# A change to a kernel

A Trainium2 kernel in Tile for eight cores. Each change is traced through the code before it is run; then its result is given, and at the end why.

## The reference

~~~python
import jax, jax.numpy as jnp
from jax import lax
import numpy as np
D_MODEL = 1024
BATCH = 1
SEQ = 2048
DEPTH = 1
CHUNK = 64
Q_BLOCK = 128
NORM_EPS = 1e-6
MASK_VALUE = -1e30
TINY = 1e-30
MIX_WIDTH = D_MODEL
HGRN_HEADS = 4
HGRN_WIDTH = MIX_WIDTH // 4
HGRN_KEY_DIM = HGRN_WIDTH // HGRN_HEADS
HGRN_VAL_DIM = HGRN_WIDTH // HGRN_HEADS
POOL_WINDOWS = (2, 4, 8, 16)
POOL_GROUPS = len(POOL_WINDOWS)
POOL_WIDTH = MIX_WIDTH // 4
POOL_GROUP_DIM = POOL_WIDTH // POOL_GROUPS
FOX_HEADS = 8
FOX_WIDTH = MIX_WIDTH // 2
FOX_HEAD_DIM = FOX_WIDTH // FOX_HEADS
IN_WIDTHS = (HGRN_WIDTH, HGRN_WIDTH, HGRN_WIDTH, HGRN_WIDTH,
             POOL_WIDTH, POOL_WIDTH,
             FOX_WIDTH, FOX_WIDTH, FOX_WIDTH, FOX_WIDTH, FOX_HEADS)
IN_WIDTH = int(sum(IN_WIDTHS))
IN_SPLIT_POINTS = tuple(int(v) for v in np.cumsum(IN_WIDTHS)[:-1])
kernel_name = "hybrid_hgrn2_pool_fox_stream_encoder"
def _rmsnorm(x, g):
    xf = x.astype(jnp.float32)
    y = xf * lax.rsqrt(jnp.mean(xf * xf, axis=-1, keepdims=True) + NORM_EPS)
    return (y * g.astype(jnp.float32)).astype(x.dtype)
def _hgrn2_chunkwise(q, k, v, log_f):
    B, T, H, dk = q.shape
    dv = v.shape[-1]
    n = T // CHUNK
    def to_chunks(a):
        return a.astype(jnp.float32).reshape(B, n, CHUNK, H, a.shape[-1]).transpose(1, 0, 3, 2, 4)
    qc, kc, vc, gc = to_chunks(q), to_chunks(k), to_chunks(v), to_chunks(log_f)
    pos = jnp.arange(CHUNK)
    causal = (pos[:, None] >= pos[None, :])[:, :, None]
    causal_f = causal.astype(jnp.float32)
    def step(S, inp):
        qi, ki, vi, gi = inp
        b = jnp.cumsum(gi, axis=2)
        diff = b[:, :, :, None, :] - b[:, :, None, :, :]
        decay = jnp.exp(jnp.where(causal, diff, 0.0)) * causal_f
        attn = jnp.einsum('bhtd,bhsd,bhtsd->bhts', qi, ki, decay)
        o = (jnp.einsum('bhts,bhsv->bhtv', attn, vi)
             + jnp.einsum('bhtd,bhdv->bhtv', qi * jnp.exp(b), S))
        b_last = b[:, :, -1, :]
        S = (jnp.exp(b_last)[..., None] * S
             + jnp.einsum('bhsd,bhsv->bhdv', ki * jnp.exp(b_last[:, :, None, :] - b), vi))
        return S, o
    S0 = jnp.zeros((B, H, dk, dv), jnp.float32)
    _, o = lax.scan(step, S0, (qc, kc, vc, gc))
    return o.transpose(1, 0, 3, 2, 4).reshape(B, T, H, dv)
def _multiscale_pool(u):
    B, T, _ = u.shape
    uf = u.astype(jnp.float32).reshape(B, T, POOL_GROUPS, POOL_GROUP_DIM)
    cs = jnp.pad(jnp.cumsum(uf, axis=1), ((0, 0), (1, 0), (0, 0), (0, 0)))
    t = jnp.arange(T, dtype=jnp.float32)
    outs = []
    for g, w in enumerate(POOL_WINDOWS):
        c = cs[:, :, g]
        upper = c[:, 1:]
        lower = jnp.pad(c[:, :T + 1 - w], ((0, 0), (w - 1, 0), (0, 0)))
        count = jnp.minimum(t + 1.0, float(w))[None, :, None]
        outs.append((upper - lower) / count - uf[:, :, g])
    return jnp.stack(outs, axis=2)
def _forgetting_attention(q, k, v, log_f):
    B, T, H, D = q.shape
    c = jnp.cumsum(log_f, axis=1).transpose(0, 2, 1)
    scale = D ** -0.5
    outs = []
    for i in range(T // Q_BLOCK):
        q0, q1 = i * Q_BLOCK, (i + 1) * Q_BLOCK
        s = jnp.einsum('bqhd,bkhd->bhqk', q[:, q0:q1], k[:, :q1]).astype(jnp.float32) * scale
        mask = (q0 + jnp.arange(Q_BLOCK))[:, None] >= jnp.arange(q1)[None, :]
        bias = jnp.where(mask, c[:, :, q0:q1, None] - c[:, :, None, :q1], 0.0)
        p = jax.nn.softmax(jnp.where(mask, s + bias, MASK_VALUE), axis=-1)
        outs.append(jnp.einsum('bhqk,bkhd->bqhd', p.astype(v.dtype), v[:, :q1]))
    return jnp.concatenate(outs, axis=1)
def setup_float32(seed: int = 0) -> dict:
    key = jax.random.key(0)
    ks = jax.random.split(key, 11)
    f32 = jnp.float32
    x = jax.random.normal(ks[0], (BATCH, SEQ, D_MODEL), f32)
    lower_bounds = jax.random.normal(ks[1], (DEPTH, HGRN_WIDTH), f32)
    pre_norm_g = 1.0 + 0.05 * jax.random.normal(ks[2], (DEPTH, D_MODEL), f32)
    w_in = jax.random.normal(ks[3], (DEPTH, D_MODEL, IN_WIDTH), f32) * D_MODEL ** -0.5
    hgrn_norm_g = 1.0 + 0.05 * jax.random.normal(ks[4], (DEPTH, HGRN_WIDTH), f32)
    fox_f_bias = jax.random.uniform(ks[5], (DEPTH, FOX_HEADS), f32, minval=1.0, maxval=4.0)
    pool_w = jax.random.normal(ks[6], (DEPTH, POOL_GROUPS, POOL_GROUP_DIM, POOL_GROUP_DIM), f32) * POOL_GROUP_DIM ** -0.5
    pool_scale = jax.random.uniform(ks[7], (DEPTH, POOL_WIDTH), f32, minval=0.5, maxval=1.5)
    w_out = jax.random.normal(ks[8], (DEPTH, MIX_WIDTH, D_MODEL), f32) * MIX_WIDTH ** -0.5
    post_norm_g = 1.0 + 0.05 * jax.random.normal(ks[9], (DEPTH, D_MODEL), f32)
    return {"x": x, "lower_bounds": lower_bounds, "pre_norm_g": pre_norm_g, "w_in": w_in,
            "hgrn_norm_g": hgrn_norm_g, "fox_f_bias": fox_f_bias, "pool_w": pool_w,
            "pool_scale": pool_scale, "w_out": w_out, "post_norm_g": post_norm_g}
def reference_float32(x, lower_bounds, pre_norm_g, w_in, hgrn_norm_g, fox_f_bias, pool_w, pool_scale, w_out, post_norm_g):
    B, T, _ = x.shape
    p = jax.nn.softmax(lower_bounds.astype(jnp.float32), axis=0)
    lbs = jnp.cumsum(p, axis=0) - p[0]
    for l in range(DEPTH):
        h = _rmsnorm(x, pre_norm_g[l])
        proj = jnp.einsum('btd,de->bte', h, w_in[l])
        q_a, f_a, i_a, g_a, u_b, g_b, q_c, k_c, v_c, g_c, f_c = jnp.split(proj, IN_SPLIT_POINTS, axis=-1)
        lb = lbs[l]
        z = f_a.astype(jnp.float32)
        f_gate = lb + (1.0 - lb) * jax.nn.sigmoid(z)
        log_f_a = jnp.log(jnp.maximum(f_gate, TINY))
        k_a = (1.0 - lb) * jax.nn.sigmoid(-z)
        hshape = (B, T, HGRN_HEADS, HGRN_KEY_DIM)
        o_a = _hgrn2_chunkwise(jax.nn.silu(q_a).reshape(hshape), k_a.reshape(hshape),
                               i_a.reshape(B, T, HGRN_HEADS, HGRN_VAL_DIM), log_f_a.reshape(hshape))
        o_a = _rmsnorm(o_a, hgrn_norm_g[l].reshape(HGRN_HEADS, HGRN_VAL_DIM)).reshape(B, T, HGRN_WIDTH)
        o_a = o_a.astype(x.dtype) * jax.nn.silu(g_a)
        pooled = _multiscale_pool(u_b)
        o_b = jnp.einsum('btgc,gcd->btgd', pooled, pool_w[l].astype(jnp.float32)).reshape(B, T, POOL_WIDTH)
        o_b = (o_b * pool_scale[l].astype(jnp.float32)).astype(x.dtype) * jax.nn.silu(g_b)
        log_f_c = jax.nn.log_sigmoid((f_c + fox_f_bias[l]).astype(jnp.float32))
        fshape = (B, T, FOX_HEADS, FOX_HEAD_DIM)
        o_c = _forgetting_attention(q_c.reshape(fshape), k_c.reshape(fshape), v_c.reshape(fshape), log_f_c)
        o_c = o_c.reshape(B, T, FOX_WIDTH).astype(x.dtype) * jax.nn.silu(g_c)
        mixed = jnp.concatenate([o_a, o_b, o_c], axis=-1)
        y = jnp.einsum('bte,ed->btd', mixed, w_out[l])
        x = x + _rmsnorm(y, post_norm_g[l])
    return x
_drawn_inputs = setup_float32
def setup_float32(seed=0):
    import zlib
    import numpy as np
    out = dict(_drawn_inputs(seed))
    spreads = {}
    factors = {}
    for name, (base, spread) in spreads.items():
        noise = np.random.default_rng([zlib.crc32(name.encode()), seed]).standard_normal(out[name].shape)
        drawn = base * np.exp(spread * noise) if base else spread * noise
        out[name] = __import__('jax').numpy.asarray(drawn.astype(out[name].dtype))
    for name, factor in factors.items():
        out[name] = (out[name] * factor).astype(out[name].dtype)
    return out
def setup_inputs():
    return {k: jnp.asarray(v).astype(jnp.bfloat16) for k, v in setup_float32(0).items()}
def reference(**inputs):
    out = reference_float32(**{k: v.astype(jnp.float32) for k, v in inputs.items()})
    return jax.tree.map(lambda v: v.astype(jnp.bfloat16), out)
~~~

## The kernel

This version passes the check below.

~~~python
import contextlib
import functools
import numpy as np
import ml_dtypes
import concourse.bass as bass
from concourse import mybir
from concourse.libnrt import (
    TRN2_NUM_CORES_PER_NODE,
    PhysicalAddress,
    get_dma_mask_from_physical,
    logical_to_physical_core_id,
)
BF = mybir.dt.bfloat16
F32 = mybir.dt.float32
ACT = mybir.ActivationFunctionType
ALU = mybir.AluOpType
AX = mybir.AxisListType
G8 = [list(range(8))]
TINY = 1e-30
EPS = 1e-6
def input_shard_spec():
    return {}
def _consts():
    ident = np.eye(128)
    k = np.arange(128)[:, None]
    q = np.arange(128)[None, :]
    neg = np.where(k > q, -1e30, 0.0)
    tri = (k <= q).astype(np.float64)
    s = (np.arange(128) % 32)[:, None]
    t = np.arange(32)[None, :]
    lv = [(s == t).astype(np.float64)]
    for m in (1, 2, 4, 8, 16):
        lv.append(((s // (2 * m) == t // (2 * m)) & (s % (2 * m) < m) & (t % (2 * m) >= m)).astype(np.float64))
    lv = np.concatenate(lv, axis=1)
    sel = np.zeros((128, 8))
    for j in range(8):
        sel[64 + j, j] = 1.0
        sel[96 + j, j] = 1.0
    chk = (np.arange(128)[:, None] // 32 == np.arange(4)[None, :]).astype(np.float64)
    main, delta, halo = [], [], []
    for w in (2, 4, 8, 16):
        d = q - k
        inw = ((d >= 0) & (d < w)).astype(np.float64)
        full = inw / w - ident
        first = inw / np.minimum(q + 1.0, w) - ident
        main.append(full)
        delta.append(first - full)
        hs = np.arange(16)[:, None] - 16
        halo.append(((q - hs) < w).astype(np.float64) / w)
    main = np.concatenate(main, axis=1)
    delta = np.concatenate(delta, axis=1)
    halo = np.concatenate(halo, axis=1)
    hz = np.zeros((32, 2, 512))
    hz[0:16, 0] = halo
    hz[16:32, 1] = halo
    blk2 = (np.arange(128)[:, None] // 64 == np.arange(2)[None, :]).astype(np.float64)
    parts = [blk2, ident, neg, tri, lv, sel, chk, main, delta]
    offs, o = [], 0
    for p in parts:
        offs.append((o, o + p.shape[1]))
        o += p.shape[1]
    return np.concatenate(parts, axis=1).astype(ml_dtypes.bfloat16), hz.reshape(32, 1024).astype(ml_dtypes.bfloat16), offs
@functools.cache
def _route(parity):
    phys = [logical_to_physical_core_id(lg, parity, trn_type="TRN2") for lg in range(TRN2_NUM_CORES_PER_NODE)]
    return {c: (phys[c], [get_dma_mask_from_physical(p, phys[c]) for p in phys[c:c + 8]]) for c in range(0, len(phys), 8)}
def kernel(tc, ins, outs):
    nc = tc.nc
    pe, dve, act, pool, sp = nc.tensor, nc.vector, nc.scalar, nc.gpsimd, nc.sync
    x, w_in, w_out = ins["x"][0], ins["w_in"][0], ins["w_out"][0]
    out = outs[0][0]
    act.preload_act_table_set("exp_and_others")
    cdata, hdata, offs = _consts()
    ne = offs[2][0]
    cdram0 = nc.inline_tensor(np.ascontiguousarray(cdata[:, 0:ne]), name="kconsts0")
    cdram = nc.inline_tensor(np.ascontiguousarray(cdata[:, ne:]), name="kconsts")
    hdram = nc.inline_tensor(hdata, name="khalo")
    first_np = np.zeros((8, 128, 1), dtype=np.float32)
    first_np[0] = 1.0
    first_dram = nc.inline_tensor(first_np, name="kfirst")
    sps = sp.partition_id()
    with tc.sbuf_pool(name="cst", bufs=1) as cst, tc.sbuf_pool(name="wk", bufs=2) as wk, \
         tc.psum_pool(name="ps", bufs=2) as ps:
        xo = cst.tile([128, 2, 1024], BF, name="xo")
        xh = cst.tile([32, 1024], BF, name="xh")
        C0 = cst.tile([128, ne], BF, name="C0")
        C = cst.tile([128, cdata.shape[1] - ne], BF, name="C")
        bhalo = cst.tile([32, 1024], BF, name="bhalo")
        blk2, ident = [C0[:, a:b] for a, b in offs[0:2]]
        neg, tri, lvm, sel, chk, bmain, bdelta = [C[:, a - ne:b - ne] for a, b in offs[2:]]
        gpre = cst.tile([128, 8], BF, name="gpre")
        wqk = cst.tile([128, 8, 128], BF, name="wqk")
        whg = cst.tile([128, 8, 128], BF, name="whg")
        wv = cst.tile([128, 8, 97], BF, name="wv")
        wg = cst.tile([128, 8, 1280], BF, name="wg")
        wo = cst.tile([128, 8, 1024], BF, name="wo")
        first = cst.tile([128, 1], F32, name="first")
        fb = cst.tile([128, 1], BF, name="fb")
        pw = cst.tile([64, 4, 64], BF, name="pw")
        gsc = cst.tile([128, 4], BF, name="gsc")
        pgb = cst.tile([128, 1024], BF, name="pgb")
        w3 = w_in.rearrange("(k p) c -> p k c", p=128)
        hd = (sps // 2) * 64
        act.dma_start(out=C0[:], in_=cdram0[:])
        act.dma_start(out=gpre[:], in_=ins["pre_norm_g"][0].rearrange("(k p) -> p k", p=128))
        for i in range(2):
            sp.dma_start(out=xo[:, i, :], in_=x[bass.ds(sps * 128 + 1024 * i, 128), :])
        def wload(dst, off, n):
            return sp.dma_start(out=dst, in_=w3[:, :, bass.ds(off, n)])
        for a in range(2):
            wload(wqk[:, :, 64 * a:64 * a + 64], sps * 64 + 1536 + 512 * a, 64)
        for a in range(2):
            wload(whg[:, :, 64 * a:64 * a + 64], hd + 256 * a, 64)
        wload(wv[:, :, 0:64], sps * 64 + 2560, 64)
        wload(wv[:, :, 64:96], sps * 32 + 512, 32)
        wload(wv[:, :, 96:97], sps + 3584, 1)
        act.dma_start(out=C[:], in_=cdram[:])
        def late_loads():
            wload(wg[:, :, 0:768], 768, 768)
            sp.dma_start(out=xh[16:32, :], in_=x[bass.ds(sps * 128 + 1008, 16), :])
            wload(wg[:, :, 768:1280], 3072, 512)
            sp.dma_start(out=first[:], in_=first_dram[bass.ds(sps, 1), :, :].rearrange("o p f -> (o p) f"))
            sp.dma_start(out=fb[:], in_=ins["fox_f_bias"][0, bass.ds(sps, 1)].partition_broadcast(128))
            sp.dma_start(out=bhalo[:], in_=hdram[:])
            sp.dma_start(out=pw[:], in_=ins["pool_w"][0].rearrange("g c d -> c g d"))
            sp.dma_start(out=gsc[:, 0:2], in_=ins["hgrn_norm_g"][0].rearrange("(k p) -> p k", p=128))
            sp.dma_start(out=gsc[:, 2:4], in_=ins["pool_scale"][0].rearrange("(k p) -> p k", p=128))
            sp.dma_start(out=wo[:], in_=w_out.rearrange("(k p) c -> p k c", p=128))
            sp.dma_start(out=pgb[:], in_=ins["post_norm_g"][0].partition_broadcast(128))
        hT = [[cst.tile([128, 4, 128], BF, name=f"hT{i}{a}") for a in range(2)] for i in range(2)]
        hG = [cst.tile([128, 8, 128], BF, name=f"hG{i}") for i in range(2)]
        hTh = cst.tile([128, 8, 32], BF, name="hTh")
        hallp = [cst.tile([128, 2, 8, 4, 128], BF, name=f"hall{i}") for i in range(2)]
        hall = [[hallp[i][:, a] for a in range(2)] for i in range(2)]
        qaug = cst.tile([128, 2048], BF, name="qaug")
        kaug = cst.tile([128, 2048], BF, name="kaug")
        vaug = cst.tile([128, 16, 65], BF, name="vaug")
        itok = cst.tile([128, 16, 32], BF, name="itok")
        vbd = cst.tile([128, 16, 4, 32], BF, name="vbd")
        lf = cst.tile([128, 16], F32, name="lf")
        lex = cst.tile([128, 17], F32, name="lex")
        cneg = cst.tile([128, 16], F32, name="cneg")
        z8 = cst.tile([128, 16], F32, name="z8")
        tri32 = cst.tile([128, 128], F32, name="tri32")
        ones32 = cst.tile([128, 128], F32, name="ones32")
        nsq = cst.tile([128, 16, 2], F32, name="nsq")
        T4 = cst.tile([128, 128], BF, name="T4")
        gate = [cst.tile([128, 1024], BF, name=f"gate{i}") for i in range(2)]
        mixed = [cst.tile([128, 1024], BF, name=f"mixed{i}") for i in range(2)]
        osf, osh = [[cst.tile([128, 8, n], BF, name=f"os{n}{i}") for i in range(2)] for n in (64, 32)]
        orf, orh = [[cst.tile([128, 8, n], BF, name=f"or{n}{i}") for i in range(2)] for n in (64, 32)]
        ysend = [cst.tile([128, 1024], BF, name=f"ysend{i}") for i in range(2)]
        yrecv = [hallp[i][:].rearrange("p a r k t -> p (a r k t)").rearrange("p (r c) -> p r c", r=8) for i in range(2)]
        Sz = [cst.tile([128, 32, 17], BF, name=f"Sz{h}") for h in range(2)]
        Uv = cst.tile([128, 32, 17], F32, name="Uv")
        Dx = cst.tile([128, 32, 17], F32, name="Dx")
        abd = cst.tile([128, 8, 4, 32], BF, name="abd")
        b0 = cst.tile([128, 512], BF, name="b0")
        gp32 = cst.tile([128, 8], F32, name="gp32")
        dve.tensor_copy(gp32[:], gpre[:])
        nh = cst.tile([128, 4], F32, name="nh")
        pool.memset(nh[:], -0.5)
        pool.memset(vaug[:, :, 64:65], 1.0)
        pool.memset(kaug[64:128, :], 1.0)
        nones = cst.tile([128, 128], BF, name="nones")
        pool.memset(nones[64:128], -1.0)
        pool.memset(T4[:], 0.0)
        pool.memset(abd[:], 0.0)
        pool.memset(lex[:, 0:1], 0.0)
        pool.memset(ones32[:], 1.0)
        pool.memset(Sz[0][64:128], 0.0)
        pool.memset(Sz[1][0:64], 0.0)
        pool.memset(Uv[0:64], 0.0)
        pool.memset(Dx[:], 0.0)
        shared = [h[:] for h in hallp] + [t[:] for t in orf + orh]
        stack = contextlib.ExitStack()
        cc = stack.enter_context(tc.collective(replica_groups=G8, shared_outs=shared, sems=11))
        def norm(xin, np_, nm):
            ss = wk.tile([np_, 1], F32, name="ss" + nm)
            scr = wk.tile([np_, 1024], BF, name="scr" + nm, tag="scr", bufs=1)
            act.activation(out=scr[:], in_=xin, func=ACT.Square, accum_out=ss[:])
            r = wk.tile([np_, 1], F32, name="rs" + nm)
            nhp = nh[0:np_, 0:1]
            dve.tensor_scalar(r[:], ss[:], 1.0 / 1024, EPS, ALU.mult, ALU.add)
            pool.tensor_tensor(r[:], r[:], nhp, ALU.pow)
            xn = wk.tile([np_, 1024], BF, name="xn" + nm, tag="xn", bufs=2)
            dve.tensor_scalar(xn[:], xin, r[:], None, ALU.mult)
            return xn
        gb3 = gpre[:].unsqueeze(2)
        def gather_h(i, a):
            inc = cc.remote_dma_broadcast_einops(hall[i][a], hT[i][a][:], remote_sem=cc.sems[2 * i + a], repeat="R p k t -> S p R k t")
            cc.wait_inc(cc.sems[2 * i + a], inc, acquire=[hall[i][a]])
        for i in range(2):
            xn = norm(xo[:, i, :], 128, "o")
            for a in range(2):
                pt = ps.tile([128, 4, 128], BF, name="pt", tag=("mm", "hg")[i])
                for k in range(4):
                    pe.transpose(pt[:, k, :], xn[:, (4 * a + k) * 128:(4 * a + k + 1) * 128], ident)
                if a == 0:
                    last_copy = dve.tensor_copy(hT[i][a][:], pt[:])
                else:
                    act.copy(hT[i][a][:], pt[:])
                gather_h(i, a)
        after = contextlib.ExitStack()
        after.enter_context(tc.issue_after(cc.last_trigger.ins))
        for i in range(2):
            for a in range(2):
                pool.tensor_tensor(hG[i][:, 4 * a:4 * a + 4], hT[i][a][:], gb3[:, 4 * a:4 * a + 4].to_broadcast([128, 4, 128]), ALU.mult)
        dep = mybir.DependencyInfo(mybir.DependencyClass.Sync, mybir.DependencyReason.DATA)
        n0 = sp.dma_start(out=xh[0:16, :], in_=x[bass.ds((sps * 128 + 2032) % 2048, 16), :])
        tc.add_manual_dep(n0.ins, cc.last_trigger.ins.name, dep, reason="loads after the gathers")
        with tc.issue_after(n0.ins):
            late_loads()
        xn = norm(xh[:], 32, "h")
        pt = ps.tile([128, 8, 32], BF, name="pt", tag="mm")
        for k in range(8):
            pe.transpose(pt[:, k, :], xn[:, k * 128:(k + 1) * 128], ident[0:32, 0:32])
        dve.tensor_tensor(hTh[:], pt[:], gb3.to_broadcast([128, 8, 32]), ALU.mult)
        with tc.issue_after(last_copy.ins):
            for w in (wqk, whg, wv):
                for k in range(8):
                    dve.tensor_scalar(w[:, k, :], w[:, k, :], gp32[:, k:k + 1], None, ALU.mult)
        dve.tensor_copy(tri32[:], tri)
        dve.scalar_tensor_tensor(b0[:], bdelta, first[:], bmain, ALU.mult, ALU.add)
        nf = cst.tile([32, 1], F32, name="nf")
        dve.tensor_scalar(nf[:], first[0:32], -1.0, 1.0, ALU.mult, ALU.add)
        bh0 = cst.tile([32, 512], BF, name="bh0")
        dve.tensor_scalar(bh0[:], bhalo[0:32, 0:512], nf[:], None, ALU.mult)
        gs32 = cst.tile([128, 4], F32, name="gs32")
        dve.tensor_copy(gs32[:], gsc[:])
        fb32 = cst.tile([128, 1], F32, name="fb32")
        dve.tensor_copy(fb32[:], fb[:])
        def scale_wo():
            for k in range(4):
                dve.tensor_scalar(wo[:, k, :], wo[:, k, :], gs32[:, k:k + 1], None, ALU.mult)
        def silu_gate(dst, psrc, n):
            e = wk.tile([128, 512], F32, name="ge", bufs=1)
            act.activation(out=e[:, 0:n], in_=psrc, func=ACT.Tanh, scale=0.5)
            dve.scalar_tensor_tensor(dst, e[:, 0:n], 1.0, psrc, ALU.add, ALU.mult)
        uh = cst.tile([32, 256], BF, name="uh")
        def halo():
            ph = ps.tile([32, 256], F32, name="ph", tag="mm")
            for k in range(8):
                pe.matmul(ph[:], hTh[:, k, :], wg[:, k, 256:512], start=(k == 0), stop=(k == 7))
            act.copy(uh[:], ph[:])
        def own_branch(i):
            p1 = ps.tile([128, 512], F32, name="p1", tag="mm")
            for k in range(8):
                pe.matmul(p1[:], hG[i][:, k, :], wg[:, k, 0:512], start=(k == 0), stop=(k == 7))
            u = wk.tile([128, 256], BF, name="u")
            act.copy(u[:], p1[:, 256:512])
            silu_gate(gate[i][:, 0:256], p1[:, 0:256], 256)
            p2 = ps.tile([128, 256], F32, name="p2", tag="mm")
            for k in range(8):
                pe.matmul(p2[:], hG[i][:, k, :], wg[:, k, 512:768], start=(k == 0), stop=(k == 7))
            silu_gate(gate[i][:, 256:512], p2[:], 256)
            p3 = ps.tile([128, 512], F32, name="p3", tag="mm")
            for k in range(8):
                pe.matmul(p3[:], hG[i][:, k, :], wg[:, k, 768:1280], start=(k == 0), stop=(k == 7))
            silu_gate(gate[i][:, 512:1024], p3[:], 512)
            band = b0[:] if i == 0 else bmain
            bh = bh0[:] if i == 0 else bhalo[0:32, 512:1024]
            pp = ps.tile([64, 4, 128], F32, name="pp", tag="mm")
            for g in range(4):
                pe.matmul(pp[:, g, :], u[:, g * 64:(g + 1) * 64], band[:, g * 128:(g + 1) * 128], start=True, stop=False)
                pe.matmul(pp[:, g, :], uh[:, g * 64:(g + 1) * 64], bh[:, g * 128:(g + 1) * 128], start=False, stop=True)
            pT = wk.tile([64, 4, 128], BF, name="pT")
            act.copy(pT[:], pp[:])
            po = ps.tile([128, 256], F32, name="po", tag="mm")
            for g in range(4):
                pe.matmul(po[:, g * 64:(g + 1) * 64], pT[:, g, :], pw[:, g, :], start=True, stop=True)
            dve.tensor_tensor(mixed[i][:, 256:512], po[:], gate[i][:, 256:512], ALU.mult)
        R = {}
        def proj(sb):
            i, hf = sb // 2, sb % 2
            cols = slice(sb * 512, (sb + 1) * 512)
            rhs = lambda k: hall[i][k // 4][:, 4 * hf:4 * hf + 4, k % 4, :]
            p = ps.tile([128, 512], F32, name="pqk", tag="mm")
            for k in range(8):
                pe.matmul(p[:], wqk[:, k, :], rhs(k), start=(k == 0), stop=(k == 7))
            act.mul(qaug[0:64, cols], p[0:64, :], 0.125)
            act.copy(kaug[0:64, cols], p[64:128, :])
            sq = wk.tile([128, 512], BF, name="sqk", bufs=1)
            act.square(sq[:], p[:])
            pn = ps.tile([128, 4, 2], F32, name="pn", tag="o", bufs=1)
            for j in range(4):
                pe.matmul(pn[:, j, :], sq[:, j * 128:(j + 1) * 128], blk2, start=True, stop=True)
            dve.tensor_copy(nsq[:, 4 * sb:4 * sb + 4, :], pn[:])
            p = ps.tile([128, 512], F32, name="phg", tag="st", bufs=3)
            for k in range(8):
                pe.matmul(p[:], whg[:, k, :], rhs(k), start=(k == 0), stop=(k == 7))
            th = wk.tile([128, 512], F32, name="th", bufs=1)
            act.activation(out=th[:], in_=p[:], func=ACT.Tanh, scale=0.5)
            if hf == 0:
                R["qB"] = wk.tile([128, 512], BF, name="qB", bufs=1)
                R["f"] = wk.tile([128, 512], F32, name="f", bufs=1)
                R["kQ"] = wk.tile([128, 512], BF, name="kQ", bufs=1)
            o = slice(64 * hf, 64 * hf + 64)
            dve.scalar_tensor_tensor(R["qB"][o, :], th[0:64, :], 1.0, p[0:64, :], ALU.add, ALU.mult)
            dve.tensor_scalar(R["f"][o, :], th[64:128, :], 0.5, 0.5, ALU.mult, ALU.add)
            dve.tensor_scalar(R["kQ"][o, :], th[64:128, :], -0.5, 0.5, ALU.mult, ALU.add)
            p = ps.tile([128, 4, 97], F32, name="pv", tag="st", bufs=3)
            for j in range(4):
                for k in range(8):
                    pe.matmul(p[:, j, :], hall[i][k // 4][:, 4 * hf + j, k % 4, :], wv[:, k, :], start=(k == 0), stop=(k == 7))
            t0 = sb * 4
            act.copy(vaug[:, t0:t0 + 4, 0:64], p[:, :, 0:64])
            act.copy(itok[:, t0:t0 + 4, :], p[:, :, 64:96])
            dve.tensor_scalar(z8[:, t0:t0 + 4], p[:, :, 96], fb32[:], None, ALU.add)
            pool.tensor_tensor(vbd[:, t0:t0 + 4], itok[:, t0:t0 + 4].unsqueeze(2).to_broadcast([128, 4, 4, 32]),
                               chk.unsqueeze(1).unsqueeze(3).to_broadcast([128, 4, 4, 32]), ALU.mult)
        def cum(i):
            t0 = 8 * i
            z = z8[:, t0:t0 + 8]
            nz = wk.tile([128, 8], F32, name="nz")
            dve.scalar_tensor_tensor(nz[:], z, -1.0, z, ALU.mult, ALU.max)
            act.activation(out=nz[:], in_=nz[:], func=ACT.Exp, scale=-1.0)
            act.activation(out=nz[:], in_=nz[:], func=ACT.Ln, bias=1.0)
            dve.scalar_tensor_tensor(lf[:, t0:t0 + 8], z, 0.0, nz[:], ALU.min, ALU.subtract)
            dve.tensor_tensor_scan(lex[:, t0 + 1:t0 + 9], ones32[:, 0:8], lf[:, t0:t0 + 8], lex[:, t0:t0 + 1], ALU.mult, ALU.add)
            pc = ps.tile([128, 8], F32, name="pc", tag="mm")
            pe.matmul(pc[:], tri32[:], lf[:, t0:t0 + 8], start=True, stop=False)
            pe.matmul(pc[:], ones32[:], lex[:, t0:t0 + 8], start=False, stop=True)
            dve.tensor_scalar(cneg[:, t0:t0 + 8], pc[:], -1.0, None, ALU.mult)
            shift_rows(i, pc[:])
        def shift_rows(i, src):
            dve.tensor_copy(T4[:, 64:72], src)
            dve.tensor_tensor(T4[:, 96:104], src, T4[:, 64:72], ALU.subtract)
            pt = ps.tile([128, 128], BF, name="ptc", tag="mm")
            pe.transpose(pt[:], T4[:], ident)
            pts = wk.tile([128, 128], BF, name="pts")
            dve.tensor_copy(pts[64:128], pt[64:128])
            for eng, a, b in ((dve, 0, 6), (pool, 6, 8)):
                eng.tensor_tensor(qaug[64:128, 1024 * i + 128 * a:1024 * i + 128 * b].rearrange("p (j t) -> p j t", t=128),
                                  pts[64:128, :].unsqueeze(1).to_broadcast([64, b - a, 128]),
                                  sel[64:128, a:b].unsqueeze(2).to_broadcast([64, b - a, 128]), ALU.mult)
        def true_max():
            nm = wk.tile([128, 2], BF, name="nm")
            dve.tensor_reduce(nm[:], nsq[:].rearrange("p t two -> p two t"), AX.X, ALU.max)
            pt = ps.tile([1, 2, 128], BF, name="ptn", tag="mm")
            for a in range(2):
                pe.transpose(pt[:, a, :], nm[:, a:a + 1], ident)
            n2 = wk.tile([1, 2], F32, name="n2")
            dve.tensor_reduce(n2[:], pt[:], AX.X, ALU.max)
            dve.tensor_tensor(n2[:, 0:1], n2[:, 0:1], n2[:, 1:2], ALU.mult)
            fl = wk.tile([1, 1], mybir.dt.int32, name="fl")
            dve.tensor_scalar(fl[:], n2[:, 0:1], 230400.0, None, ALU.is_gt)
            flag = nc.values_load(fl[:], min_val=0, max_val=1)
            with tc.If(flag != 0, preferred_fallthrough_block=False):
                mx = wk.tile([128, 16], F32, name="mx")
                for qt in range(16):
                    nch = qt // 4 + 1
                    mc = wk.tile([128, 4], F32, name="mc")
                    for ch in range(nch):
                        n = min(512, (qt + 1) * 128 - ch * 512)
                        ks = slice(ch * 512, ch * 512 + n)
                        st = ps.tile([128, 512], F32, name="st", tag="st", bufs=3)
                        pe.matmul(st[:, 0:n], qaug[0:64, qt * 128:(qt + 1) * 128], kaug[0:64, ks], start=True, stop=False)
                        pe.matmul(st[:, 0:n], nones[64:128, :], qaug[64:128, ks], start=False, stop=(ch != nch - 1))
                        if ch == nch - 1:
                            pe.matmul(st[:, n - 128:n], neg, ident, start=False, stop=True)
                        dve.tensor_reduce(mc[:, ch:ch + 1], st[:, 0:n], AX.X, ALU.max)
                    dve.tensor_reduce(mx[:, qt:qt + 1], mc[:, 0:nch], AX.X, ALU.max)
                dve.tensor_scalar(mx[:], mx[:], -1.0, None, ALU.mult)
                for i in range(2):
                    shift_rows(i, mx[:, 8 * i:8 * i + 8])
        def hgrn(i):
            qB, f, kQ = R["qB"], R["f"], R["kQ"]
            qP = wk.tile([128, 512], BF, name="qP", bufs=1)
            dve.tensor_scalar(f[:], f[:], TINY, None, ALU.max)
            pr = lambda t, m: t[:].rearrange("p (b t m) -> p b t m", t=2, m=m)
            qP = wk.tile([128, 512], BF, name="qP", bufs=1)
            dve.tensor_tensor(qP[:], qB[:], f[:], ALU.mult)
            tmp = wk.tile([128, 2, 4, 6, 32], BF, name="ltmp", bufs=1)
            LA = [ps.tile([128, 4, 4, 32], F32, name=f"LA{h}", tag="hg") for h in range(2)]
            def level(dst, l, kk, qq):
                for h in range(2):
                    r = slice(64 * h, 64 * h + 64)
                    for c in range(16):
                        c4, j = c % 4, c // 4
                        o = dst[h][32 * c4:32 * c4 + 32, j, l, :]
                        pe.matmul(o, kk[r, c * 32:c * 32 + 32], qq[r, c * 32:c * 32 + 32], start=True, stop=True,
                                  tile_position=(64 * h, 32 * c4))
            level(LA, 0, kQ, qB)
            level(LA, 1, kQ, qP)
            tot = f
            m = 1
            lm6 = lvm.rearrange("p (l t) -> p l t", l=6)
            for l in range(2, 7):
                tv = tot[:].rearrange("p (b t) -> p b t", t=2)
                A, B = tv[:, :, 0], tv[:, :, 1]
                nb = 512 // (2 * m)
                q2, k2 = pr(qP, m), pr(kQ, m)
                dve.tensor_tensor(q2[:, :, 1, :], q2[:, :, 1, :], A.unsqueeze(2).to_broadcast([128, nb, m]), ALU.mult)
                pool.tensor_tensor(k2[:, :, 0, :], k2[:, :, 0, :], B.unsqueeze(2).to_broadcast([128, nb, m]), ALU.mult)
                nt = wk.tile([128, nb], F32, name=f"tot{l}", bufs=1)
                dve.tensor_tensor(nt[:], A, B, ALU.mult)
                tot = nt
                m *= 2
                if l < 4:
                    level(LA, l, kQ, qP)
                if l == 3:
                    for h in range(2):
                        dve.tensor_tensor(tmp[:, h, :, 0:4, :], LA[h][:], lm6[:, 0:4, :].unsqueeze(1).to_broadcast([128, 4, 4, 32]), ALU.mult)
                    LB = [ps.tile([128, 4, 2, 32], F32, name=f"LB{h}", tag="hg") for h in range(2)]
                if l in (4, 5):
                    level(LB, l - 4, kQ, qP)
            for h in range(2):
                dve.tensor_tensor(tmp[:, h, :, 4:6, :], LB[h][:], lm6[:, 4:6, :].unsqueeze(1).to_broadcast([128, 4, 2, 32]), ALU.mult)
            t6 = tmp[:].rearrange("p h j l t -> p (h j) l t")
            dve.tensor_tensor(t6[:, :, 0:3], t6[:, :, 0:3], t6[:, :, 3:6], ALU.add)
            dve.tensor_tensor(t6[:, :, 0], t6[:, :, 0], t6[:, :, 1], ALU.add)
            for c4 in range(4):
                r = slice(32 * c4, 32 * c4 + 32)
                dve.tensor_tensor(abd[r, :, c4, :], t6[r, :, 0], t6[r, :, 2], ALU.add)
            pk = ps.tile([128, 4, 128], BF, name="pk", tag="mm")
            for j in range(4):
                pe.transpose(pk[:, j, :], kQ[:, j * 128:(j + 1) * 128], ident)
            kt = wk.tile([128, 4, 128], BF, name="kt", bufs=1)
            act.copy(kt[:], pk[:])
            pu = ps.tile([128, 16, 32], F32, name="pu", tag="hg")
            for h in range(2):
                for j in range(4):
                    pe.matmul(pu[64 * h:64 * h + 64, 4 * j:4 * j + 4, :], kt[:, j, 64 * h:64 * h + 64], vbd[:, 8 * i + 4 * h + j], start=True, stop=True)
            act.copy(Uv[:, :, 1:17], pu[:].rearrange("p c v -> p v c"))
            dve.tensor_copy(Dx[:, :, 1:17], tot[:].unsqueeze(1).to_broadcast([128, 32, 16]))
            fl = lambda t, r: t[r].rearrange("p v c -> p (v c)")
            for h in range(2):
                r = slice(64 * h, 64 * h + 64)
                if h == 1:
                    dve.tensor_copy(Uv[64:128, :, 0], Sz[0][0:64, :, 16])
                elif i == 1:
                    dve.tensor_copy(Uv[0:64, :, 0], Sz[1][64:128, :, 16])
                dve.tensor_tensor_scan(fl(Sz[h], r), fl(Dx, r), fl(Uv, r), 0.0, ALU.mult, ALU.add)
            poh = ps.tile([128, 8, 32], F32, name="poh", tag="hg")
            for h in range(2):
                for j in range(4):
                    T = 4 * h + j
                    for c4 in range(4):
                        c = 4 * j + c4
                        pe.matmul(poh[32 * c4:32 * c4 + 32, T, :], qP[:, c * 32:c * 32 + 32], Sz[h][:, :, c], start=True, stop=False,
                                  tile_position=(0, 32 * c4), skip_group_check=True)
                    pe.matmul(poh[:, T, :], abd[:, T].rearrange("p c t -> p (c t)"), itok[:, 8 * i + T, :], start=False, stop=True, skip_group_check=True)
            act.copy(osh[i][:], poh[:])
            a2a(osh[i], orh[i], 4 + i)
        def fox(sb):
            PT = wk.tile([128, 4 * sb + 4, 512], BF, name=f"PT{sb}", tag=f"PT{sb % 2}", bufs=1)
            nk = 4 * sb + 4
            for kb in range(nk):
                q0 = max(0, kb - 4 * sb) * 128
                st = ps.tile([128, 512], F32, name="st", tag="st", bufs=3)
                diag = kb >= 4 * sb
                pe.matmul(st[:, q0:], kaug[:, kb * 128:(kb + 1) * 128], qaug[:, sb * 512 + q0:(sb + 1) * 512], start=True, stop=not diag)
                if diag:
                    pe.matmul(st[:, q0:q0 + 128], ident, neg, start=False, stop=True)
                act.activation(out=PT[:, kb, q0:], in_=st[:, q0:], func=ACT.Exp, bias=cneg[:, kb:kb + 1])
            o = ps.tile([128, 4, 65], F32, name="o", tag="o", bufs=1)
            for qt in range(4):
                for kb in range(4 * sb + qt + 1):
                    pe.matmul(o[:, qt, :], PT[:, kb, qt * 128:(qt + 1) * 128], vaug[:, kb, :], start=(kb == 0), stop=(kb == 4 * sb + qt))
            rc = wk.tile([128, 4], F32, name="rc")
            dve.reciprocal(rc[:], o[:, :, 64])
            h = 4 * (sb % 2)
            dve.tensor_tensor(osf[sb // 2][:, h:h + 4, :], o[:, :, 0:64], rc[:].unsqueeze(2).to_broadcast([128, 4, 64]), ALU.mult)
        def a2a(src, dst, sem):
            inc = cc.remote_dma_broadcast_einops(dst[:], src[:], remote_sem=cc.sems[sem], rearrange="R p S f -> S p R f")
            cc.wait_inc(cc.sems[sem], inc, acquire=[dst[:]])
        def to_rank0(dst, src, sems):
            n = TRN2_NUM_CORES_PER_NODE
            for arm in tc.SwitchCoreId([mybir.EngineType.Pool], n=n if _route(0) == _route(1) else 4 * n):
                route = _route(arm.node_id_4 & 1)
                r = arm.logical % 8
                root, masks = route[arm.logical % n - r]
                pa = PhysicalAddress.from_phys(root)
                for m, sem in enumerate(sems):
                    c = slice(m * 512, (m + 1) * 512)
                    cc.remote_dma(dst[:, r, c], src[:, c], remote_sem=sem, pid=pa.pnc, routing_id=pa.rid, dma_engine_mask=masks[r])
                if r == 0:
                    for m, sem in enumerate(sems):
                        cc.wait_inc(sem, sum(bin(e).count("1") for e in masks), acquire=[dst[:, :, m * 512:(m + 1) * 512]])
        F = {}
        def finish_h(i):
            oa = orh[i][:]
            sq = wk.tile([128, 8, 32], F32, name="sq")
            dve.tensor_tensor(sq[:], oa, oa, ALU.mult)
            hs = wk.tile([128, 4], F32, name="hs")
            dve.tensor_reduce(hs[:], sq[:].rearrange("p (h a) v -> p h (a v)", a=2), AX.X, ALU.add)
            dve.tensor_scalar(hs[:], hs[:], 1.0 / 64, 4 * EPS, ALU.mult, ALU.add)
            pool.tensor_tensor(hs[:], hs[:], nh[:], ALU.pow)
            on = wk.tile([128, 8, 32], BF, name="on")
            dve.tensor_tensor(on[:].rearrange("p (h a) v -> p h a v", a=2), oa.rearrange("p (h a) v -> p h a v", a=2),
                              hs[:].unsqueeze(2).unsqueeze(3).to_broadcast([128, 4, 2, 32]), ALU.mult)
            mx, gt = mixed[i], gate[i]
            dve.tensor_tensor(mx[:, 0:256], on[:].rearrange("p s v -> p (s v)"), gt[:, 0:256], ALU.mult)
            mT = F[i, "m"] = wk.tile([128, 8, 128], BF, name="mT")
            pm = ps.tile([128, 4, 128], BF, name="pm", tag="mm")
            for k in range(4):
                pe.transpose(pm[:, k, :], mx[:, k * 128:(k + 1) * 128], ident)
            dve.tensor_copy(mT[:, 0:4], pm[:])
            tag = ("mm", "hg")[i]
            y = F[i, "y"] = [ps.tile([128, 512], F32, name=f"y{n}", tag=tag) for n in range(2)]
            for n in range(2):
                for k in range(4):
                    pe.matmul(y[n][:], mT[:, k, :], wo[:, k, n * 512:(n + 1) * 512], start=(k == 0), stop=False)
        def finish(i):
            mx, gt, mT, yy = mixed[i], gate[i], F[i, "m"], F[i, "y"]
            pm = ps.tile([128, 4, 128], BF, name="pm2", tag="st", bufs=3)
            for h in range(2):
                c = slice(512 + 256 * h, 768 + 256 * h)
                dve.tensor_tensor(mx[:, c].rearrange("p (s d) -> p s d", s=4), orf[i][:, 4 * h:4 * h + 4, :],
                                  gt[:, c].rearrange("p (s d) -> p s d", s=4), ALU.mult)
                for k in (2 * h, 2 * h + 1):
                    pe.transpose(pm[:, k, :], mx[:, 512 + k * 128:512 + (k + 1) * 128], ident)
                (act.copy if h else dve.tensor_copy)(mT[:, 4 + 2 * h:6 + 2 * h], pm[:, 2 * h:2 * h + 2])
            ss = wk.tile([128, 2], F32, name="yss")
            yps = []
            yp = wk.tile([128, 1024], F32, name="yp", bufs=1)
            for n in range(2):
                y = yy[n]
                for k in range(4, 8):
                    pe.matmul(y[:], mT[:, k, :], wo[:, k, n * 512:(n + 1) * 512], start=False, stop=(k == 7))
                scr = wk.tile([128, 512], BF, name="yscr", tag="scr", bufs=1)
                act.activation(out=scr[:], in_=y[:], func=ACT.Square, accum_out=ss[:, n:n + 1])
                dve.tensor_tensor(yp[:, n * 512:(n + 1) * 512], y[:], pgb[:, n * 512:(n + 1) * 512], ALU.mult)
            r = wk.tile([128, 1], F32, name="yr")
            dve.tensor_tensor(r[:], ss[:, 0:1], ss[:, 1:2], ALU.add)
            dve.tensor_scalar(r[:], r[:], 1.0 / 1024, 4 * EPS, ALU.mult, ALU.add)
            pool.tensor_tensor(r[:], r[:], nh[:, 0:1], ALU.pow)
            for n in range(2):
                c = slice(n * 512, (n + 1) * 512)
                dve.scalar_tensor_tensor(ysend[i][:, c], yp[:, c], r[:], xo[:, i, c], ALU.mult, ALU.add)
            if i == 0:
                inc = cc.remote_dma_broadcast_einops(yrecv[i], ysend[i][:], remote_sem=cc.sems[8], repeat="R p c -> S p R c")
                cc.wait_inc(cc.sems[8], inc, acquire=[yrecv[i]])
            else:
                to_rank0(yrecv[i], ysend[i][:], cc.sems[9:11])
            o3 = out[1024 * i:1024 * i + 1024, :].rearrange("(r p) c -> p r c", p=128)
            for c in ((slice(0, 1024),), (slice(0, 512), slice(512, 1024)))[i]:
                sp.dma_start(out=o3[:, :, c], in_=yrecv[i][:, :, c])
        proj(0)
        proj(1)
        cum(0)
        hgrn(0)
        halo()
        own_branch(0)
        proj(2)
        proj(3)
        cum(1)
        scale_wo()
        after.close()
        true_max()
        fox(0)
        hgrn(1)
        fox(1)
        a2a(osf[0], orf[0], 6)
        own_branch(1)
        finish_h(0)
        finish(0)
        fox(2)
        fox(3)
        a2a(osf[1], orf[1], 7)
        finish_h(1)
        finish(1)
        stack.close()
~~~

## The check

Each version is built for the chip and then run in the instruction-level simulator with its race detector on. The run must end, and the outputs must be finite and agree with the reference within bounds. A version can fail by a data race, a semaphore race, a deadlock, NaN or inf, wrong values, a read of memory that it has not written, or a refusal by the build. The simulator fills memory that was never written with NaN and refuses most reads of bytes that still belong to an earlier tile. Tile gives a tile its slot at its first write; tiles of one tag take their slots in the order in which the code first writes them, while other ready work may be reordered; a deadlock over slots is found when the kernel is built.

## Change 1, to the kernel above

~~~diff
--- before.py
+++ after.py
@@ -166,6 +166,8 @@
         pool.memset(nones[64:128], -1.0)
         pool.memset(T4[:], 0.0)
         pool.memset(abd[:], 0.0)
+        zer = cst.tile([128, 128], BF, name="zer")
+        pool.memset(zer[:], 0.0)
         pool.memset(lex[:, 0:1], 0.0)
         pool.memset(ones32[:], 1.0)
         pool.memset(Sz[0][64:128], 0.0)
@@ -292,13 +294,13 @@
             th = wk.tile([128, 512], F32, name="th", bufs=1)
             act.activation(out=th[:], in_=p[:], func=ACT.Tanh, scale=0.5)
             if hf == 0:
-                R["qB"] = wk.tile([128, 512], BF, name="qB", bufs=1)
-                R["f"] = wk.tile([128, 512], F32, name="f", bufs=1)
-                R["kQ"] = wk.tile([128, 512], BF, name="kQ", bufs=1)
+                R[i, "qB"] = wk.tile([128, 512], BF, name="qB", bufs=2)
+                R[i, "f"] = wk.tile([128, 512], F32, name="f", bufs=2)
+                R[i, "kQ"] = wk.tile([128, 512], BF, name="kQ", bufs=2)
             o = slice(64 * hf, 64 * hf + 64)
-            dve.scalar_tensor_tensor(R["qB"][o, :], th[0:64, :], 1.0, p[0:64, :], ALU.add, ALU.mult)
-            dve.tensor_scalar(R["f"][o, :], th[64:128, :], 0.5, 0.5, ALU.mult, ALU.add)
-            dve.tensor_scalar(R["kQ"][o, :], th[64:128, :], -0.5, 0.5, ALU.mult, ALU.add)
+            dve.scalar_tensor_tensor(R[i, "qB"][o, :], th[0:64, :], 1.0, p[0:64, :], ALU.add, ALU.mult)
+            dve.tensor_scalar(R[i, "f"][o, :], th[64:128, :], 0.5, 0.5, ALU.mult, ALU.add)
+            dve.tensor_scalar(R[i, "kQ"][o, :], th[64:128, :], -0.5, 0.5, ALU.mult, ALU.add)
             p = ps.tile([128, 4, 97], F32, name="pv", tag="st", bufs=3)
             for j in range(4):
                 for k in range(8):
@@ -365,7 +367,7 @@
                 for i in range(2):
                     shift_rows(i, mx[:, 8 * i:8 * i + 8])
         def hgrn(i):
-            qB, f, kQ = R["qB"], R["f"], R["kQ"]
+            qB, f, kQ = R[i, "qB"], R[i, "f"], R[i, "kQ"]
             qP = wk.tile([128, 512], BF, name="qP", bufs=1)
             dve.tensor_scalar(f[:], f[:], TINY, None, ALU.max)
             pr = lambda t, m: t[:].rearrange("p (b t m) -> p b t m", t=2, m=m)
@@ -444,8 +446,9 @@
             act.copy(osh[i][:], poh[:])
             a2a(osh[i], orh[i], 4 + i)
         def fox(sb):
-            PT = wk.tile([128, 4 * sb + 4, 512], BF, name=f"PT{sb}", tag=f"PT{sb % 2}", bufs=1)
             nk = 4 * sb + 4
+            o = ps.tile([128, 4, 65], F32, name="o", tag="o", bufs=1)
+            pe.matmul(o[:], zer[:], zer[:].unsqueeze(2)[:, 0:4].to_broadcast([128, 4, 65]), start=True, stop=False, skip_group_check=True)
             for kb in range(nk):
                 q0 = max(0, kb - 4 * sb) * 128
                 st = ps.tile([128, 512], F32, name="st", tag="st", bufs=3)
@@ -453,11 +456,10 @@
                 pe.matmul(st[:, q0:], kaug[:, kb * 128:(kb + 1) * 128], qaug[:, sb * 512 + q0:(sb + 1) * 512], start=True, stop=not diag)
                 if diag:
                     pe.matmul(st[:, q0:q0 + 128], ident, neg, start=False, stop=True)
-                act.activation(out=PT[:, kb, q0:], in_=st[:, q0:], func=ACT.Exp, bias=cneg[:, kb:kb + 1])
-            o = ps.tile([128, 4, 65], F32, name="o", tag="o", bufs=1)
-            for qt in range(4):
-                for kb in range(4 * sb + qt + 1):
-                    pe.matmul(o[:, qt, :], PT[:, kb, qt * 128:(qt + 1) * 128], vaug[:, kb, :], start=(kb == 0), stop=(kb == 4 * sb + qt))
+                PT = wk.tile([128, 512], BF, name="PT", tag="PT", bufs=8)
+                act.activation(out=PT[:, q0:], in_=st[:, q0:], func=ACT.Exp, bias=cneg[:, kb:kb + 1])
+                for qt in range(q0 // 128, 4):
+                    pe.matmul(o[:, qt, :], PT[:, qt * 128:(qt + 1) * 128], vaug[:, kb, :], start=False, stop=(kb == 4 * sb + qt), skip_group_check=True)
             rc = wk.tile([128, 4], F32, name="rc")
             dve.reciprocal(rc[:], o[:, :, 64])
             h = 4 * (sb % 2)
@@ -540,25 +542,25 @@
         proj(0)
         proj(1)
         cum(0)
-        hgrn(0)
-        halo()
-        own_branch(0)
         proj(2)
         proj(3)
         cum(1)
-        scale_wo()
-        after.close()
         true_max()
+        hgrn(0)
         fox(0)
-        hgrn(1)
         fox(1)
         a2a(osf[0], orf[0], 6)
-        own_branch(1)
+        halo()
+        own_branch(0)
+        scale_wo()
+        hgrn(1)
+        fox(2)
         finish_h(0)
         finish(0)
-        fox(2)
         fox(3)
         a2a(osf[1], orf[1], 7)
+        own_branch(1)
         finish_h(1)
         finish(1)
+        after.close()
         stack.close()
~~~

### Trace

1. Hunks.
 - Hunk 1 adds `zer`, [128,128] BF in `cst`, zeroed on Pool.
 - Hunk 2 keys `R` by `(i, name)` and gives tags `qB`, `f`, `kQ` two slots.
 - Hunk 3 makes `hgrn` read `R[i, ...]`.
 - Hunk 4 moves the PSUM tile `o` (tag `o`, one slot) to the top of `fox` and adds a zero matmul into it.
 - Hunk 5 makes `PT` one [128,512] tile per `kb`, tag `PT`, 8 slots. The PV matmuls move inside the `kb` loop with `start=False`.
 - Hunk 6 reorders the calls and moves `after.close()` to the end.

2. Space. Old `PT` tags cost 12·1024 + 16·1024 = 28672 B per partition; the new tag costs 8·1024 = 8192 B. Added: `qB` 1024, `f` 2048, `kQ` 1024, `zer` 256. The total falls. PSUM stays at mm 2, hg 2, st 3, o 1, which is 8 banks. `o` is 4·65·4 = 1040 B, inside one bank.

3. New operands. `zer[:].unsqueeze(2)[:, 0:4].to_broadcast([128, 4, 65])` is [128,4,1] stretched to 260 columns with an inner step of 0, starting at partition 0. The stationary operand is [128,128], so the output is 128 partitions by 260 fp32 columns, under 512. Both are SBUF bf16, K = 128 on each side. The only writer of `zer` is `pool.memset(zer[:], 0.0)`, which covers all of it, and Tile orders that read after the write. The product is 0, not NaN.

4. Does accumulation into `o` survive four interleaved groups in one bank? Had each group used `start=True`, one would clear another's bits. Here only the zero matmul has it. The Trainium skill's PSUM page says such a matmul clears the bank's bits over its quadrants, then overwrites and sets bits for the columns written. All 260 columns on all four quadrants are therefore 0 with bit set, and every later `start=False` adds. The zero matmul overlaps every later write, so the tracked write-after-write dependence keeps it first; the TensorE page has matmuls start and complete in program order. The scores' own `start=True` goes to `st` banks, never this one.

5. Trips of the `fox` loop, for sb = 0.
 - kb=0: q0 = 0, `PT[:, 0:512]` written, qt 0..3 read; stop at qt=0.
 - kb=1: q0 = 128, columns 128..511 written, qt 1..3 read.
 - kb=3: q0 = 384, columns 384..511 written, qt 3 only.
 For sb = 3: kb=0..12 have q0 = 0; kb=15 has q0 = 384. Block qt receives kb = 0..4sb+qt, the same set as the removed loop `for kb in range(4 * sb + qt + 1)`. No unwritten column of a `PT` slot is read. The last contribution to qt carries `stop=(kb == 4 * sb + qt)`.

6. Slot reuse. The ninth `PT` takes the slot of the first, whose four matmuls wait on its exp, on `vaug`, written earlier in code, and on `o`, already held. `st` cycles over three slots, each freed by its exp. `o` of fox(1) waits for the `dve.reciprocal` and `dve.tensor_tensor` reads of fox(0); those need only PE work earlier in code. The prior tag users, `pn` in `proj`, are all before fox(0). No cycle forms. DVE reading `o` beside PE writing it is excluded, because the reads depend on all four slices' final matmuls.

7. Does proj(2) overwrite what hgrn(0) still needs? Now proj(2), proj(3) precede hgrn(0). `R[0,...]` takes the first slot of each tag and `R[1,...]` the second, and the key is `i = sb // 2`: sb 0,1 give 0, sb 2,3 give 1. `hgrn(i)` looks up the same key. `vbd` and `itok` are indexed by 8i+..., so proj(2..3) writes entries 8..15 and hgrn(0) reads 0..7. With `bufs=1` this would have been a slot deadlock; with two it closes.

8. State through `hgrn`. `Uv[0:64, :, 0]` for i=1 copies `Sz[1][64:128, :, 16]`, written by hgrn(0), still earlier in code. `abd`, `Dx`, `Uv` are fixed tiles with tracked hazards. The `hg` sequence LA, LB, pu, poh is unchanged within a call.

9. `cum` and `true_max`. cum(1) starts from `lex[:, 8]` left by cum(0). `true_max` reads `nsq` for all 16 tiles, filled by proj(0..3), and any shifted rows land before fox(0). hgrn does not touch `qaug` or `nsq`, so its move across the `If` changes no value.

10. The tail of the order. `halo()` writes `uh` before own_branch(0); `gate[0]`, `mixed[0][:, 256:512]` and `scale_wo()` all precede finish_h(0). own_branch(1) precedes finish_h(1). In finish_h(0), the two `y` tiles hold both `mm` slots until finish(0), and the next call is finish(0), whose `pm2` uses tag `st`. finish_h(1) holds `hg`, unused thereafter. fox(3)'s `st` tiles come behind `pm2` in tag order, so they may wait for `orf[0]`; that transfer needs fox(0), fox(1) on each peer, and hgrn(0) for the sem 4 trigger ahead of it, all earlier in code, so peers do not wait in a ring.

11. Collectives. Triggers now go sem 4, 6, 5, 8, 7, then 9 and 10, alike on all cores; each semaphore still has one transfer and one `wait_inc`. `yrecv[0]` reuses `hallp[0]`. A sender reaches sem 8 after `orf[0]` and `orh[0]` arrived from every core, which follows each core's fox(0), fox(1) and hgrn(0), hence all its reads of `hall[0]` in proj(0), proj(1). `yrecv[1]` on rank 0 likewise follows fox(3) and hgrn(1).

12. Can the longer `after` block form a cycle? It adds NoSync edges from later instructions of the trigger's engine to `cc.last_trigger.ins`, fixed when the block was entered, that is the fourth gather. That trigger needs `hT[1][1]` and peers' readiness; ready signals are exempt from the edges. All newly covered work (the a2a triggers, `pool.tensor_tensor` calls) is later in code and feeds nothing into that gather. What is new is that the `If` and the `SwitchCoreId` arms now lie inside the block. Their edges point backward, to an instruction ahead of those units; how the builder records such edges is not printed, so this stays a residual risk rather than a finding.

13. Weighing. No fault was found. The riskiest new access is the `start=False` accumulation of four slices in one bank, closed by the full-width `pe.matmul(o[:], zer[:], ...start=True...)`. Next is proj(2) ahead of hgrn(0), closed by `bufs=2` with the `(i, name)` key. The remaining doubt is the edge recording of step 12. The forecast is a pass.

Verdict before the run: it passes the check (chance of passing: 82 in 100).

### Result

The version passed the check.

## Why change 1 passed

A near version gave wrong values:

~~~text
AssertionError: relative error 3.603398e-01 > 2e-2
assert 0.3603397967464585 < 0.02
~~~

From that version to this one:

~~~diff
--- before.py
+++ after.py
@@ -295,11 +295,11 @@
             act.activation(out=th[:], in_=p[:], func=ACT.Tanh, scale=0.5)
             if hf == 0:
-                R["qB"] = wk.tile([128, 512], BF, name="qB", bufs=2)
-                R["f"] = wk.tile([128, 512], F32, name="f", bufs=2)
-                R["kQ"] = wk.tile([128, 512], BF, name="kQ", bufs=2)
+                R[i, "qB"] = wk.tile([128, 512], BF, name="qB", bufs=2)
+                R[i, "f"] = wk.tile([128, 512], F32, name="f", bufs=2)
+                R[i, "kQ"] = wk.tile([128, 512], BF, name="kQ", bufs=2)
             o = slice(64 * hf, 64 * hf + 64)
-            dve.scalar_tensor_tensor(R["qB"][o, :], th[0:64, :], 1.0, p[0:64, :], ALU.add, ALU.mult)
-            dve.tensor_scalar(R["f"][o, :], th[64:128, :], 0.5, 0.5, ALU.mult, ALU.add)
-            dve.tensor_scalar(R["kQ"][o, :], th[64:128, :], -0.5, 0.5, ALU.mult, ALU.add)
+            dve.scalar_tensor_tensor(R[i, "qB"][o, :], th[0:64, :], 1.0, p[0:64, :], ALU.add, ALU.mult)
+            dve.tensor_scalar(R[i, "f"][o, :], th[64:128, :], 0.5, 0.5, ALU.mult, ALU.add)
+            dve.tensor_scalar(R[i, "kQ"][o, :], th[64:128, :], -0.5, 0.5, ALU.mult, ALU.add)
             p = ps.tile([128, 4, 97], F32, name="pv", tag="st", bufs=3)
             for j in range(4):
@@ -368,5 +368,5 @@
                     shift_rows(i, mx[:, 8 * i:8 * i + 8])
         def hgrn(i):
-            qB, f, kQ = R["qB"], R["f"], R["kQ"]
+            qB, f, kQ = R[i, "qB"], R[i, "f"], R[i, "kQ"]
             qP = wk.tile([128, 512], BF, name="qP", bufs=1)
             dve.tensor_scalar(f[:], f[:], TINY, None, ALU.max)
@@ -460,5 +460,5 @@
                 act.activation(out=PT[:, q0:], in_=st[:, q0:], func=ACT.Exp, bias=cneg[:, kb:kb + 1])
                 for qt in range(q0 // 128, 4):
-                    pe.matmul(o[:, qt, :], PT[:, qt * 128:(qt + 1) * 128], vaug[:, kb, :], start=False, stop=(kb == nk - 1), skip_group_check=True)
+                    pe.matmul(o[:, qt, :], PT[:, qt * 128:(qt + 1) * 128], vaug[:, kb, :], start=False, stop=(kb == 4 * sb + qt), skip_group_check=True)
             rc = wk.tile([128, 4], F32, name="rc")
             dve.reciprocal(rc[:], o[:, :, 64])
~~~

The weakest spot is `proj(2)` and `proj(3)` running ahead of `hgrn(0)`. The rule comes from the code: `R` is an ordinary Python dictionary, filled while the kernel is traced, so a lookup returns whatever tile was stored last under that key. `proj(2)` has `hf == 0` and stores new tiles.

In the near version the key is only the name, so `hgrn(0)` fetches the tiles of half 1, while its `vbd` and `itok` entries come from half 0. It also changes them in place: `f` by the clamp to `TINY`, `kQ` by the `k2` products. `hgrn(1)` then starts from a `kQ` already decayed. Every access is ordered and every byte written, so only the comparison sees it: `relative error 3.603398e-01 > 2e-2`.

`R[i, "qB"]`, `R[i, "f"]` and `R[i, "kQ"]` keep the halves apart; `bufs=2`, present in both versions, keeps both sets alive. In the kernel before the change, `hgrn(0)` ran before `proj(2)`, so the bare name was safe.

The `stop` expression differs too, but the Trainium skill's PSUM page measures `last_mm` as having no observable effect on hardware, so it is likely not a cause in the simulator either. No run separates the two edits.

The trace in hindsight. Step 7 decided it: the `(i, name)` key and two slots. It weighed losing the slots, a "slot deadlock" (not run), and not losing the key, which is what the near version did.

Step 11 is false in "each semaphore still has one transfer and one `wait_inc`". For `cc.sems[9:11]` every arm sends, but `wait_inc` stands under `if r == 0:`, so seven of the eight ranks declare none; its conclusion stands.

Step 12 left the edge recording around the `If` and switch arms open because the builder is not printed; the pass settles that this version builds and runs. Step 4's accumulation into `o` also held in the simulator.

To carry over. When calls that share a Python dictionary of tiles are reordered, check which tile each lookup returns at trace time; extra slots keep both tiles alive but do not choose between them.
